# A change to a kernel

A Trainium2 kernel in raw Bass. Each change is traced through the code before it is run; then its result is given, and at the end why.

## The inputs

From the reference program:

~~~python
D_MODEL = 1024
BATCH = 1
SEQ = 256
DEPTH = 2
N_MIXERS = 2
N_EVEN = (DEPTH + 1) // 2
N_ODD = DEPTH // 2
N_MOD = 6
POOL_WINDOWS = (2, 4, 8, 16)
N_POOL_GROUPS = len(POOL_WINDOWS)
POOL_GROUP_DIM = D_MODEL // N_POOL_GROUPS
N_HEADS = 8
HEAD_DIM = D_MODEL // (2 * N_HEADS)
V_HEAD_DIM = 2 * HEAD_DIM
LAMBDA_VEC_INIT_STD = 0.1
N_BUCKETS = 32
MAX_DISTANCE = 128
Q_BLOCK = 128
D_FF = ((8 * D_MODEL // 3 + 255) // 256) * 256
N_EXPERTS = 8
TOP_K = 2
D_FF_EXPERT = 7 * D_MODEL // 2
EPS = 1e-6
kernel_name = "hybrid_pool_diffattn_moe_trunk"
_drawn_inputs = setup_inputs
def setup_inputs(seed: int = 0) -> dict:
    key = jax.random.key(seed)
    ks = jax.random.split(key, 17)
    f32 = jnp.float32
    D = D_MODEL
    nrm = lambda k, shape, fan_in: jax.random.normal(k, shape, f32) * (fan_in ** -0.5)
    return {
        "x": jax.random.normal(ks[0], (BATCH, SEQ, D), f32),
        "c": jax.random.normal(ks[1], (BATCH, D), f32),
        "w_mod": nrm(ks[2], (DEPTH, D, N_MOD * D), D) * 0.5,
        "b_mod": 0.01 * jax.random.normal(ks[3], (DEPTH, N_MOD * D), f32),
        "norm_g": 1.0 + 0.05 * jax.random.normal(ks[4], (DEPTH, 4, D), f32),
        "pool_w": nrm(ks[5], (N_EVEN, N_POOL_GROUPS, POOL_GROUP_DIM, POOL_GROUP_DIM), POOL_GROUP_DIM),
        "pool_scale": 1.0 + 0.1 * jax.random.normal(ks[6], (N_EVEN, D), f32),
        "w_qkv": nrm(ks[7], (N_ODD, D, 3 * D), D),
        "w_o": nrm(ks[8], (N_ODD, D, D), D),
        "subln_g": 1.0 + 0.05 * jax.random.normal(ks[9], (N_ODD, V_HEAD_DIM), f32),
        "lambda_vecs": LAMBDA_VEC_INIT_STD * jax.random.normal(ks[10], (N_ODD, 4, HEAD_DIM), f32),
        "rel_bias": 0.5 * jax.random.normal(ks[11], (N_BUCKETS, N_HEADS), f32),
        "ffn_w_gu": nrm(ks[12], (N_EVEN, D, 2 * D_FF), D),
        "ffn_w_down": nrm(ks[13], (N_EVEN, D_FF, D), D_FF),
        "w_router": nrm(ks[14], (N_ODD, D, N_EXPERTS), D),
        "moe_w_gu": nrm(ks[15], (N_ODD, N_EXPERTS, D, 2 * D_FF_EXPERT), D),
        "moe_w_down": nrm(ks[16], (N_ODD, N_EXPERTS, D_FF_EXPERT, D), D_FF_EXPERT),
    }
def setup_inputs(seed=0):
    import zlib
    import numpy as np
    out = dict(_drawn_inputs(seed))
    spreads = {}
    factors = {}
    for name, (base, spread) in spreads.items():
        noise = np.random.default_rng([zlib.crc32(name.encode()), seed]).standard_normal(out[name].shape)
        drawn = base * np.exp(spread * noise) if base else spread * noise
        out[name] = __import__('jax').numpy.asarray(drawn.astype(out[name].dtype))
    for name, factor in factors.items():
        out[name] = (out[name] * factor).astype(out[name].dtype)
    return out
~~~

## The kernel

This version passes the check below. Parts that the changes do not touch are left out, as marked.

~~~python
import math
from contextlib import ExitStack
import numpy as np
import concourse.bass as bass
from concourse import mybir
from concourse.alu_op_type import AluOpType as ALU
ACT = mybir.ActivationFunctionType
AX_X = mybir.AxisListType.X
F32 = mybir.dt.float32
F32R = mybir.dt.float32r
BF16 = mybir.dt.bfloat16
I32 = mybir.dt.int32
U32 = mybir.dt.uint32
P = 128
D = 1024
S = 256
T = S // P
KC = D // P
EPS = 1e-6
N_MOD = 6
WINDOWS = (2, 4, 8, 16)
NH = 8
# ... lines 23 to 26 left out
NE = 8
# ... lines 28 to 30 left out
RAW = 6
SPL = 3
UNIT = 2048
FC = 256
NCF = FF // FC
# ... lines 36 to 55 stand in the diff
    r, q, n = (v + (LOOP_TURNS - 1) * w for v, w in zip((r, q, n), (TURN_UNITS, 3 * LOOP_STEPS, TURN_MODS)))
    for s in range(LOOP_STEPS * LOOP_TURNS, NCF - 1):
        mods = TAIL_MODS[s - LOOP_STEPS * LOOP_TURNS]
        steps.append((s, r, q, mods, n))
# ... lines 60 to 63 left out
R_GROUP = [R_QKV + 2 * g + sum(len(m) for m in QKV_MODS[:g]) for g in range(6)]
R_WO, Q_WO = R_GROUP[5] + 2, Q_QKV + 12
R_MOE, Q_MOE = R_WO + 4, Q_WO + 4
STEP = 6
EXPERT_UNITS = STEP * NCE
# ... lines 69 to 80 stand in the diff
def shape_constants():
    consts = np.zeros((P, 5, P), np.float32)
    consts[:, 0] = np.eye(P)
    consts[:, 1] = 1.0
    consts[:, 2] = np.triu(np.ones((P, P)), 1)
# ... lines 86 to 106 left out
def build_trunk(nc, x, c, w_mod, b_mod, norm_g, pool_w, pool_scale, w_qkv, w_o, subln_g, lambda_vecs,
# ... lines 108 to 112 left out
    with ExitStack() as ctx:
        def sb(name, shape, dt=F32):
            return ctx.enter_context(nc.sbuf_tensor(name, shape, dt))
        def sem(name):
            return ctx.enter_context(nc.semaphore(name))
        def early(name, shape, dt=F32):
            return before_experts.enter_context(nc.sbuf_tensor(name, shape, dt))
        sb("pad0", [P, 32])
        raw = sb("raw", [P, RAW, UNIT])
        whi = sb("whi", [P, SPL, UNIT], F32R)
        wlo = sb("wlo", [P, SPL, UNIT], F32R)
        xs = sb("xs", [P, T, D])
        hs = sb("hs", [P, T, D])
        thi = sb("thi", [P, UNIT], F32R)
        tlo = sb("tlo", [P, UNIT], F32R)
        ahi = sb("ahi", [P, 512], F32R)
        alo = sb("alo", [P, 512], F32R)
        tmp = sb("tmp", [P, 2304])
        consts = sb("consts", [P, 5, P])
# ... lines 132 to 134 left out
        silu_c = sb("silu_c", [P, KC])
        ss = sb("ss", [P, 16])
        rstd = sb("rstd", [P, 16])
        minus_half = sb("minus_half", [P, 8])
# ... lines 139 to 143 left out
        numbers = sb("numbers", [P, 4])
        plan = sb("plan", [P, 4])
        slot_gate = sb("slot_gate", [P, 1])
# ... lines 147 to 152 stand in the diff
        ghi = thi[:, 0:D].rearrange("p (k s) -> p k s", k=KC)
        glo = tlo[:, 0:D].rearrange("p (k s) -> p k s", k=KC)
        sg = tmp[:, 0:512]
        actf = tmp[:, 512:1024]
        sel = tmp[:, 1024:1280].rearrange("p (t s) -> p t s", t=T)
# ... lines 158 to 163 left out
        oh = [rt[:, 64 + 16 * i:80 + 16 * i].rearrange("p (t e) -> p t e", t=T) for i in range(2)]
        mask = rt[:, 96:112].rearrange("p (t e) -> p t e", t=T)
        w2 = rt[:, 112:120]
# ... lines 167 to 173 stand in the diff
        ysb = early("ysb", [P, T, D])
        gain = early("gain", [P, 2, D])
        before_experts.close()
        whx0 = sb("whx0", [P, UNIT], F32R)
        wlx0 = sb("wlx0", [P, UNIT], F32R)
# ... lines 179 to 186 left out
        pool_m = scr[:, 0:4 * 384].rearrange("p (g s) -> p g s", g=4)
        poolw = scr[:, 1536:3584].rearrange("p (g c e) -> p g c e", g=4, c=2)
        onehot = scr[0:N_BUCKETS, 3584:3840]
        relb = scr[0:N_BUCKETS, 3840:3848]
        bias_row = scr[0:NH, 3848:3848 + S + P]
# ... lines 192 to 197 stand in the diff
        moe_out = scr[:, 2048:4096].rearrange("p (t d) -> p t d", t=T)
        y_e = scr[:, 4096:5120]
        hg = hs[:, 0, :]
        pooled_t = ysb[:, :, :].rearrange("p t (k s) -> p (t k) s", s=S)
        bias_t = ysb[:, :, :].rearrange("p t (k s) -> p (t k) s", s=S)
# ... lines 203 to 205 left out
        ps = ctx.enter_context(nc.psum_tensor("ps", [P, 8, 512], F32))
        def bank(b, n=512):
            return ps[:, b, 0:n]
        raw_loaded = [sem(f"raw_loaded{i}") for i in range(RAW)]
        hi_ready = sem("hi_ready")
        unit_done = sem("unit_done")
        unit_used = sem("unit_used")
        x_loaded = sem("x_loaded")
        c_loaded = sem("c_loaded")
        consts_loaded = sem("consts_loaded")
        pool_loaded = [sem(f"pool_loaded{i}") for i in range(2)]
        small_loaded = sem("small_loaded")
        lam_loaded = sem("lam_loaded")
        wr_loaded = sem("wr_loaded")
# ... lines 220 to 226 stand in the diff
        gemv = sem("gemv")
        row_ps = sem("row_ps")
        row_done = sem("row_done")
        shift_done = sem("shift_done")
        gated = sem("gated")
        scaled = sem("scaled")
        scale_folded = sem("scale_folded")
        ss_ready = sem("ss_ready")
        half_ready = sem("half_ready")
        ms_ready = sem("ms_ready")
        rstd_ready = sem("rstd_ready")
# ... lines 238 to 240 left out
        h_ready = sem("h_ready")
        ht_ps = sem("ht_ps")
        ht_hi = sem("ht_hi")
        ht_lo = sem("ht_lo")
        ht32_ready = sem("ht32_ready")
        x_done = sem("x_done")
# ... lines 247 to 256 left out
        pooled_ready = sem("pooled_ready")
        mix_ps = sem("mix_ps")
# ... lines 259 to 309 left out
        block = ctx.enter_context(nc.Block())
        @block.sync
        def _(sp):
# ... lines 313 to 319 stand in the diff
                    sp.dma_start(view, src).then_inc(raw_loaded[r % RAW], 16)
            def mod_unit(l, g, pair):
                def halves(dst):
                    for kk in range(2):
                        yield (dst[:, kk * D:(kk + 1) * D],
                               w_mod[l].rearrange("(p k) f -> p k f", k=KC)[:, pair * 2 + kk, g * D:(g + 1) * D])
                return halves
            def gu_unit(w, width, chunk, kh):
                def halves(dst):
                    v = dst.rearrange("p (k g j) -> p k g j", k=4, g=2)
                    src = w.rearrange("(k p) f -> p k f", p=P)
# ... lines 331 to 338 left out
            def col_unit(w, col, kh):
                def halves(dst):
                    v = dst.rearrange("p (k j) -> p k j", k=4)
                    src = w.rearrange("(k p) f -> p k f", p=P)
                    for i in range(2):
# ... lines 344 to 353 stand in the diff
            def ffn_step(s, r, mods, it=0):
                load(r, it * (TURN_UNITS // RAW), gu_unit(w_gu, FF, it * LOOP_STEPS + s + 1, 0))
                load(r + 1, it * (TURN_UNITS // RAW), gu_unit(w_gu, FF, it * LOOP_STEPS + s + 1, 1))
                for i, (l, g, pair) in enumerate(mods):
                    load(r + 2 + i, it * (TURN_UNITS // RAW), mod_unit(l, g, it * 2 + pair))
# ... lines 359 to 398 left out
            sp.wait_ge(route_ready, 1)
# ... lines 400 to 402 left out
            for t in range(T):
                sp.wait_ge(x_done, 3 * T + t + 1)
                sp.dma_start(out[0].rearrange("(t p) d -> p t d", p=P)[:, t, :], xs[:, t, :]).then_inc(stored, 16)
# ... lines 406 to 438 stand in the diff
            inverse_roots(0, 0)
            pool.wait_ge(scale_loaded, 16)
            pool.wait_ge(pool_loaded[1], 16)
            for ch in range(2):
                pool.tensor_tensor(poolw[:, :, ch, :], poolw[:, :, ch, :], rows[:, 6, :].rearrange("p (g e) -> p g e", g=4),
                                   ALU.mult).then_inc(scale_folded, 1)
            pool.dma_start(lamv, lambda_vecs[0].partition_broadcast(P)).then_inc(lam_loaded, 16)
            pool.dma_start(subln[:, :], subln_g[0, :].partition_broadcast(P)).then_inc(lam_loaded, 16)
            pool.dma_start(wr[:, :, :], w_router[0].rearrange("(k p) e -> p k e", p=P)).then_inc(wr_loaded, 16)
# ... lines 448 to 473 stand in the diff
                pool.wait_ge(omse_ready, half + 1)
# ... lines 475 to 482 stand in the diff
                pool.dma_start(acc[0:S, :].rearrange("(t p) d -> p t d", p=P), moe_out).then_inc(acc_cleared, 16)
                pool.dma_start(acc[S:S + P, :], moe_out[:, 0, :]).then_inc(acc_cleared, 16)
            inverse_roots(2, 2)
            inverse_roots(3, 0)
            pool.wait_ge(h_ready, 4 * T)
            pool.dma_start(h_dram.rearrange("(t p) d -> p t d", p=P), hs[:, :, :]).then_inc(h_stored, 16)
            pool.wait_ge(h_stored, 16)
            pool.wait_ge(acc_cleared, 64)
            def experts(ps_no):
# ... lines 492 to 515 left out
                pool.dma_start(dst, acc_dram[ps_no][0:S, :].rearrange("(t p) d -> p t d", p=P)).then_inc(acc_loaded, 16)
# ... lines 517 to 522 left out
        def _(act):
            def high(r, q, rounds=0, qo=0):
                act.wait_ge(raw_loaded[r % RAW], 32 * (r // RAW + 1) + 32 * rounds)
                if q >= SPL - 1:
                    act.wait_ge(unit_used, max(q - SPL + 1, 1) + qo)
                act.activation(whi[:, q % SPL, :], raw[:, r % RAW, :], ACT.Copy).then_inc(hi_ready, 1)
            def square_x(i):
                for t in range(T):
                    if i == 0:
                        act.wait_ge(x_loaded, 16)
                    else:
# ... lines 534 to 546 stand in the diff
            def finish_shift(l, g):
                act.wait_ge(row_ps, row_rank(l, g))
                b = ROW_BANK[l][g]
# ... lines 550 to 569 stand in the diff
                act.wait_ge(unit_used, 3 * s + 2 + it * 3 * LOOP_STEPS)
                b = 2 * (s % 2)
                act.activation(sg.rearrange("p (j s) -> p j s", j=2), ps[:, b:b + 2, 0:FC], ACT.Silu).then_inc(f_sg, 1)
                act.wait_ge(f_act, s + 1 + it * LOOP_STEPS)
                act.activation(ahi[:, :], actf, ACT.Copy).then_inc(f_ahi, 1)
# ... lines 575 to 598 left out
            def qkv_out(g):
                act.wait_ge(unit_used, Q_QKV + 2 * g + 2)
                src = ps[:, 4 + 2 * (g % 2):6 + 2 * (g % 2), :]
# ... lines 602 to 676 left out
            def experts(ps_no):
# ... lines 678 to 689 left out
                def expert(e, first, last):
# ... lines 691 to 714 left out
                    for b in range(2):
                        act.activation(y_e[:, 512 * b:512 * b + 512], bank(4 + b), ACT.Copy,
                                       scale=1.0 if last else slot_gate[:, 0:1]).then_inc(y_ready, 1)
# ... lines 718 to 739 left out
        def _(dve):
# ... lines 741 to 745 left out
            def low(r, q, rounds=0, qo=0):
                dve.wait_ge(hi_ready, q + 1 + qo)
                dve.tensor_tensor(wlo[:, q % SPL, :], raw[:, r % RAW, :], whi[:, q % SPL, :].bitcast(F32),
                                  ALU.subtract).then_inc(unit_done, 1)
            def low_from(dst, src, hi_part, sem_out):
                dve.tensor_tensor(dst, src, hi_part.bitcast(F32), ALU.subtract).then_inc(sem_out, 1)
            def gemv_unit(r, l, g, cols, n, rounds=0, ro=0, no=0):
                dve.wait_ge(raw_loaded[r % RAW], 32 * (r // RAW + 1) + 32 * rounds)
                row = rows[:, ROW[l][g], :]
                if n > 0:
                    dve.wait_ge(unit_done, r + ro)
                dve.scalar_tensor_tensor(row, raw[:, r % RAW, 0:D], cols(0), row, ALU.mult, ALU.add).then_inc(gemv, 1)
                dve.wait_ge(gemv, n + 1 + no)
                dve.scalar_tensor_tensor(row, raw[:, r % RAW, D:2 * D], cols(1), row, ALU.mult, ALU.add).then_inc(unit_done, 1)
            def gemv_units(r, mods, n):
                for i, (l, g, pair) in enumerate(mods):
# ... lines 762 to 774 stand in the diff
                        dve.tensor_tensor(row, src, gv, ALU.mult).then_inc(row_done, 1)
            def inverse_root(i, col):
# ... lines 777 to 814 stand in the diff
                    dve.scalar_tensor_tensor(xs[:, t, :], ysb[:, t, :], rs, xs[:, t, :], ALU.mult, ALU.add).then_inc(x_done, 1)
            def low_transposed(i):
# ... lines 817 to 844 stand in the diff
                if i:
                    dve.wait_ge(lam_prod, 1)
                dve.tensor_tensor_reduce(lamj, lamv[:, 2 * i, :], lamv[:, 2 * i + 1, :], 1.0, 0.0,
                                         ALU.mult, ALU.add, lam[:, i:i + 1]).then_inc(lam_prod, 1)
            dve.wait_ge(lam_exp, 1)
# ... lines 850 to 855 stand in the diff
                dve.wait_ge(f_sg, s + 1 + so)
                b = 2 * (s % 2)
                dve.tensor_tensor(actf.rearrange("p (j s) -> p j s", j=2), sg.rearrange("p (j s) -> p j s", j=2),
                                  ps[:, b:b + 2, FC:2 * FC], ALU.mult).then_inc(f_act, 1)
# ... lines 860 to 999 left out
            def experts(ps_no):
# ... lines 1001 to 1078 left out
                if ps_no == 0:
                    finish_rows(1, (5,))
                    dve.wait_ge(row_done, done_rank(1, 5))
# ... lines 1082 to 1097 left out
                dve.wait_ge(over_ready, 1)
                experts(1)
            gv = rows[:, ROW[1][5], :]
# ... lines 1101 to 1107 stand in the diff
                dve.scalar_tensor_tensor(xs[:, t, :], ysb[:, t, :], rs, xs[:, t, :], ALU.mult, ALU.add).then_inc(x_done, 1)
        @block.tensor
        def _(pe):
            def row_sum(l, g):
                for h in range(2):
                    mm = pe.matmul(bank(ROW_BANK[l][g] + h), ones, rows[:, ROW[l][g], h * 512:h * 512 + 512], start=True, stop=True)
                mm.then_inc(row_ps, 1)
            def transposes(done, heads=False):
                for b in range(4):
                    if heads:
                        pe.wait_ge(on_ready, 2 * b + 2)
                    for k in (2 * b, 2 * b + 1):
                        for t in range(T):
                            c0 = (k % 2) * S + t * P
                            mm = pe.transpose(ps[:, b, c0:c0 + P], hs[:, t, k * P:k * P + P], ident)
                    mm.then_inc(done, 1)
            def three(out, a_hi, a_lo, b_hi, b_lo, start, stop, check):
                pe.matmul(out, a_hi, b_hi, start=start, stop=False, skip_group_check=check)
                pe.matmul(out, a_hi, b_lo, start=False, stop=False, skip_group_check=check)
                return pe.matmul(out, a_lo, b_hi, start=False, stop=stop, skip_group_check=check)
            def zero_bank(b):
# ... lines 1129 to 1144 stand in the diff
                    for k in (2 * b, 2 * b + 1):
# ... lines 1146 to 1173 stand in the diff
                    sl = (q + kh) % SPL
# ... lines 1175 to 1181 stand in the diff
                                o = ps[:, 2 * (s % 2) + jj, g * S:g * S + S]
                                mm = three(o, whi[:, sl, c0:c0 + P], wlo[:, sl, c0:c0 + P], thi3[:, k, :], tlo3[:, k, :],
                                           k == 0 and g == 0, k == KC - 1 and g == 1, True)
                    mm.then_inc(unit_used, 1)
            def ffn_down(s, r, q, it=0, last=False):
                pe.wait_ge(f_alo, s + 1 + it * LOOP_STEPS)
                pe.wait_ge(unit_done, r + 1 + it * TURN_UNITS)
                sl = q % SPL
                for jj in range(2):
                    for t in range(T):
                        a = slice(jj * S + t * P, jj * S + t * P + P)
                        for half in range(2):
                            w = slice(jj * D + half * 512, jj * D + half * 512 + 512)
                            mm = three(bank(4 + 2 * t + half), ahi[:, a], alo[:, a], whi[:, sl, w], wlo[:, sl, w],
                                       False, last and jj == 1, True)
                mm.then_inc(unit_used, 1)
            ffn_gate_up(0, R_FFN, 0, first=True)
            pe.wait_ge(zeros_ready, 1)
            pe.wait_ge(x_done, T)
# ... lines 1201 to 1438 left out
    consts, pool_m, onehot = shape_constants()
# ... lines 1440 to 1451 left out
~~~

## The check

Each version is built for the chip and then run in the instruction-level simulator with its race detector on. The run must end, and the outputs must be finite and agree with the reference within bounds. A version can fail by a data race, a semaphore race, a deadlock, NaN or inf, wrong values, a read of memory that it has not written, or a refusal by the build. The simulator fills memory that was never written with NaN and refuses most reads of bytes that still belong to an earlier tile.

## Change 1, to the kernel above

~~~diff
--- before.py
+++ after.py
@@ -36,20 +36,26 @@
 FCE = 512
 NCE = FE // FCE
 MRING = 6
-MIXER_MODS = [(0, g, pair) for pair in range(4) for g in range(3)]
-FFN_MODS = [(0, g, pair) for pair in range(4) for g in (3, 4)]
+HEAD = [(1, 0), (2, 0), (1, 1), (1, 2), (2, 1), (1, 3), (0, 0), (0, 1), (2, 2), (0, 2),
+        (0, 3), (2, 3), (4, 0), (3, 0), (4, 1), (3, 1), (4, 2), (3, 2), (4, 3), (3, 3)]
+ON_PE = (2, 3)
+def head_rank(r):
+    return sum((g in ON_PE) == (HEAD[r][0] in ON_PE) for g, _ in HEAD[:r + 1])
+PE_HEAD = sum(g in ON_PE for g, _ in HEAD)
+DVE_HEAD = len(HEAD) - PE_HEAD
+GATE_USED = max(head_rank(r) for r, (g, _) in enumerate(HEAD) if g == 2)
 LOOP_STEPS = 4
 LOOP_MODS = [[(1, 0, 0), (1, 1, 0)], [(1, 2, 0)], [(1, 0, 1), (1, 1, 1)], [(1, 2, 1)]]
 LOOP_TURNS = (NCF - 1) // LOOP_STEPS
 TAIL_MODS = [[(0, 5, 0), (0, 5, 1), (0, 5, 2)], [(0, 5, 3), (1, 3, 0), (1, 3, 1)]]
 QKV_MODS = [[(1, 3, 2), (1, 3, 3)], [(1, 4, 0), (1, 4, 1)], [(1, 4, 2), (1, 4, 3)], [(1, 5, 0), (1, 5, 1)],
             [(1, 5, 2), (1, 5, 3)], []]
-R_FFN, Q_FFN = len(MIXER_MODS) + len(FFN_MODS), 0
+R_FFN, Q_FFN = len(HEAD), 0
 TURN_MODS = sum(len(m) for m in LOOP_MODS)
 TURN_UNITS = 3 * LOOP_STEPS + TURN_MODS
 assert TURN_UNITS % RAW == 0 and 3 * LOOP_STEPS % SPL == 0
 def ffn_steps():
-    r, q, n, steps = R_FFN + 2, 2, R_FFN, []
+    r, q, n, steps = R_FFN + 2, 2, DVE_HEAD, []
     for s in range(LOOP_STEPS):
         steps.append((s, r, q, LOOP_MODS[s], n))
         r, q, n = r + 3 + len(LOOP_MODS[s]), q + 3, n + len(LOOP_MODS[s])
@@ -69,12 +75,14 @@
 PRE = 4
 assert EXPERT_UNITS % RAW == 0 and EXPERT_UNITS % MRING == 0
 ROW = [[0, 1, 2, 3, 4, 5], [6, 0, 1, 2, 3, 4]]
-ROW_ORDER = [[1, 0, 2, 4, 3, 5], [1, 0, 2, 3, 4, 5]]
-ROW_BANK = [[4, 6, 6, 0, 2, 2], [2, 0, 0, 2, 0, 6]]
+ROW_ORDER = [[2, 5], [1, 0, 2, 3, 4, 5]]
+ROW_BANK = [[None, None, 0, None, None, 2], [2, 0, 0, 2, 0, 6]]
 ROW_GAIN = {1: 0, 2: 1, 4: 2, 5: 3}
+def gain_loads(i):
+    return 16 * (i // 2 if i % 2 else i // 2 - 1)
 SCATTER = ((0, 0, 0), (0, 1, 1), (1, 0, 7), (1, 1, 6))
 def row_rank(l, g):
-    return 6 * l + ROW_ORDER[l].index(g) + 1
+    return sum(len(order) for order in ROW_ORDER[:l]) + ROW_ORDER[l].index(g)
 def done_rank(l, g):
     return sum((b % 3 == 0) == (g % 3 == 0)
                for a in range(l + 1) for b in ROW_ORDER[a] if row_rank(a, b) <= row_rank(l, g))
@@ -147,6 +155,8 @@
         from_token = sb("from_token", [P, 1], I32)
         to_token = sb("to_token", [P, 1], I32)
         flag = sb("flag", [P, 1], I32)
+        cols = sb("cols", [P, 8, KC])
+        modc = sb("modc", [P, 5, KC])
         ident, ones, before, slots, reverse = (consts[:, i, :] for i in range(5))
         thi3 = thi[:, :].rearrange("p (k s) -> p k s", k=KC)
         tlo3 = tlo[:, :].rearrange("p (k s) -> p k s", k=KC)
@@ -167,7 +177,7 @@
         cnt = rt[:, 120:124]
         diff = rt[:, 124:126]
         top_idx = sb("top_idx", [P, T, 8], U32)
-        sb("pad1", [P, 16])
+        sb("pad1", [P, 56])
         before_experts = ExitStack()
         rows = early("rows", [P, 7, D])
         scr = early("scr", [P, 6 * D])
@@ -192,6 +202,10 @@
         lamv = scr[:, 4352:4608].rearrange("p (v d) -> p v d", v=4)
         lamj = scr[:, 4608:4672]
         bias_rev = scr[:, 4096:6144].rearrange("p (h k) -> p h k", h=NH)
+        mcol = scr[0:8 * KC, 4672:4672 + P]
+        shift_row = scr[0:1, 4800:4800 + D]
+        silu_b = gain[:, 0, :].rearrange("p (k m) -> p k m", k=KC)
+        hv = tmp[:, 0:UNIT]
         qk_t = scr[:, 0:4096].rearrange("p (m s) -> p m s", m=2 * NH)
         vs = scr[:, 4096:6144].rearrange("p (t e) -> p t e", t=T)
         ht32 = scr[:, 0:2048].rearrange("p (k s) -> p k s", k=KC)
@@ -220,7 +234,19 @@
         scale_loaded = sem("scale_loaded")
         gain_loaded = [sem(f"gain_loaded{i}") for i in range(2)]
         bmod_loaded = [sem(f"bmod_loaded{i}") for i in range(4)]
-        mixer_rows_zeroed = sem("mixer_rows_zeroed")
+        first_gain_loaded = sem("first_gain_loaded")
+        mcol_loaded = sem("mcol_loaded")
+        cols_ps = sem("cols_ps")
+        cols_ready = sem("cols_ready")
+        silu_spread = sem("silu_spread")
+        pe_used = sem("pe_used")
+        shift_copied = sem("shift_copied")
+        col_ps = sem("col_ps")
+        col_step = sem("col_step")
+        col_ready = sem("col_ready")
+        m1_ps = sem("m1_ps")
+        pooled_done = sem("pooled_done")
+        ht_v = sem("ht_v")
         rows_zeroed = sem("rows_zeroed")
         zeros_ready = sem("zeros_ready")
         silu_ready = sem("silu_ready")
@@ -313,7 +339,11 @@
             def load(r, rounds, halves):
                 if 3 <= r < RAW:
                     sp.wait_ge(raw_loaded[r - 3], 32)
-                if r >= RAW:
+                if RAW <= r < R_FFN + 2 and HEAD[r - RAW][0] in ON_PE:
+                    sp.wait_ge(pe_used, head_rank(r - RAW))
+                elif RAW <= r < R_FFN + 2:
+                    sp.wait_ge(unit_done, head_rank(r - RAW))
+                elif r >= RAW:
                     sp.wait_ge(unit_done, r - RAW + 1 + rounds * RAW)
                 dst = raw[:, r % RAW, :]
                 for view, src in halves(dst):
@@ -344,10 +374,16 @@
                         yield v[:, 2 * i:2 * i + 2, :], src[:, kh * 4 + 2 * i:kh * 4 + 2 * i + 2, col:col + 512]
                 return halves
             sp.dma_start(silu_c[:, :], c.rearrange("a (p k) -> (a p) k", k=KC)).then_inc(c_loaded, 16)
-            for r, mod in enumerate(MIXER_MODS + FFN_MODS):
-                load(r, 0, mod_unit(*mod))
-                if r == RAW + 2:
+            for r, (g, pair) in enumerate(HEAD):
+                load(r, 0, mod_unit(0, g, pair))
+                if r == 5:
                     sp.dma_start(xs[:, :, :], x[0].rearrange("(t p) d -> p t d", p=P)).then_inc(x_loaded, 16)
+                    sp.dma_start(pool_m, pool_in.rearrange("p (g s) -> p g s", g=4)).then_inc(pool_loaded[0], 16)
+                if r == 9:
+                    sp.dma_start(poolw, pool_w[0].rearrange("g (c p) e -> p g c e", p=P)).then_inc(pool_loaded[1], 16)
+                    sp.dma_start(rows[:, 6, :], pool_scale[0, :].partition_broadcast(P)).then_inc(scale_loaded, 16)
+                if r == 11:
+                    sp.dma_start(gain[:, 1, :], norm_g[0, 1, :].partition_broadcast(P)).then_inc(first_gain_loaded, 16)
             w_gu, w_dn = ffn_w_gu[0], ffn_w_down[0]
             load(R_FFN, 0, gu_unit(w_gu, FF, 0, 0))
             load(R_FFN + 1, 0, gu_unit(w_gu, FF, 0, 1))
@@ -406,33 +442,28 @@
             sp.wait_ge(stored, 16 * T)
         @block.gpsimd
         def _(pool):
+            pool.dma_start(mcol[0:6 * KC, :], b_mod[0, :].rearrange("(r j) -> r j", j=P)).then_inc(mcol_loaded, 16)
+            for i in range(2):
+                pool.dma_start(mcol[(6 + i) * KC:(7 + i) * KC, :],
+                               norm_g[0, 2 * i, :].rearrange("(r j) -> r j", j=P)).then_inc(mcol_loaded, 16)
+            pool.dma_start(consts[:, :, :], consts_in[:, 0:5 * P].rearrange("p (i s) -> p i s", i=5)).then_inc(consts_loaded, 16)
+            pool.dma_start(rows[0:1, 2, :], b_mod[0:1, 2 * D:3 * D]).then_inc(bmod_loaded[0], 16)
             pool.dma_start(relb, rel_bias).then_inc(small_loaded, 16)
             pool.dma_start(onehot, onehot_in).then_inc(small_loaded, 16)
-            pool.wait_ge(mixer_rows_zeroed, 1)
-            pool.dma_start(rows[0:1, 0:3, :], b_mod[0:1, 0:3 * D].rearrange("a (g d) -> a g d", d=D)).then_inc(bmod_loaded[0], 16)
             pool.memset(bias_row[:, S:S + P], NEG).then_inc(dist_ready, 1)
-            pool.dma_start(consts[:, :, :], consts_in[:, 0:5 * P].rearrange("p (i s) -> p i s", i=5)).then_inc(consts_loaded, 16)
-            pool.memset(rows[:, 3:6, :], 0.0).then_inc(rows_zeroed, 1)
+            pool.memset(minus_half[:, :], -0.5).then_inc(half_ready, 1)
+            pool.memset(rows[:, 5, :], 0.0).then_inc(rows_zeroed, 1)
             pool.memset(zeros[:, :], 0.0).then_inc(zeros_ready, 1)
-            pool.memset(minus_half[:, :], -0.5).then_inc(half_ready, 1)
-            def load_gain(i):
+            pool.wait_ge(rows_zeroed, 1)
+            pool.dma_start(rows[0:1, 5, :], b_mod[0:1, 5 * D:6 * D]).then_inc(bmod_loaded[1], 16)
+            def next_gain(i, before):
+                pool.wait_ge(row_done, done_rank(*before))
                 pool.dma_start(gain[:, i % 2, :], norm_g[i // 4, i % 4, :].partition_broadcast(P)).then_inc(gain_loaded[i % 2], 16)
-            def next_gain(i):
-                l, j = divmod(i - 2, 4)
-                pool.wait_ge(row_done, done_rank(l, (1, 2, 4, 5)[j]))
-                load_gain(i)
-            pool.wait_ge(unit_done, 3)
-            load_gain(0)
-            pool.wait_ge(unit_done, 7)
-            pool.wait_ge(rows_zeroed, 1)
-            pool.dma_start(rows[0:1, 3:6, :], b_mod[0:1, 3 * D:6 * D].rearrange("a (g d) -> a g d", d=D)).then_inc(bmod_loaded[1], 16)
-            load_gain(1)
-            pool.dma_start(pool_m, pool_in.rearrange("p (g s) -> p g s", g=4)).then_inc(pool_loaded[0], 16)
-            pool.dma_start(poolw, pool_w[0].rearrange("g (c p) e -> p g c e", p=P)).then_inc(pool_loaded[1], 16)
-            pool.dma_start(rows[:, 6, :], pool_scale[0, :].partition_broadcast(P)).then_inc(scale_loaded, 16)
             def inverse_roots(i, col):
                 for t in range(T):
                     cc = 4 * i + col + t
+                    pool.wait_ge(ss_ready, cc + 1)
+                    pool.tensor_scalar(ss[:, cc:cc + 1], ss[:, cc:cc + 1], EPS, None, ALU.add).then_inc(ms_ready, 1)
                     pool.wait_ge(ms_ready, cc + 1)
                     pool.tensor_tensor(rstd[:, cc:cc + 1], ss[:, cc:cc + 1], minus_half[:, 0:1], ALU.pow).then_inc(rstd_ready, 1)
             pool.wait_ge(half_ready, 1)
@@ -448,26 +479,24 @@
             pool.dma_start(numbers[:, 0:3], consts_in[:, 5 * P:5 * P + 3]).then_inc(wr_loaded, 16)
             pool.wait_ge(dist_ready, 2)
             pool.dma_start(bias_dram, bias_row).then_inc(dist_stored, 16)
-            next_gain(2)
-            next_gain(3)
+            next_gain(3, (0, 2))
             inverse_roots(0, 2)
-            pool.wait_ge(x_done, T)
+            inverse_roots(1, 0)
             pool.memset(rows[:, 0:3, :], 0.0).then_inc(rows_zeroed, 1)
             pool.memset(rows[:, 6, :], 0.0).then_inc(rows_zeroed, 1)
             pool.wait_ge(rows_zeroed, 3)
             pool.dma_start(rows[0:1, 0:3, :], b_mod[1:2, D:4 * D].rearrange("a (g d) -> a g d", d=D)).then_inc(bmod_loaded[2], 16)
             pool.dma_start(rows[0:1, 6, :], b_mod[1:2, 0:D]).then_inc(bmod_loaded[2], 16)
-            inverse_roots(1, 0)
-            pool.wait_ge(h_ready, 2 * T)
+            pool.wait_ge(col_ps, 3)
             pool.memset(rows[:, 3:5, :], 0.0).then_inc(rows_zeroed, 1)
             pool.wait_ge(rows_zeroed, 4)
             pool.dma_start(rows[0:1, 3:5, :], b_mod[1:2, 4 * D:6 * D].rearrange("a (g d) -> a g d", d=D)).then_inc(bmod_loaded[3], 16)
-            next_gain(4)
+            next_gain(4, (0, 2))
             pool.wait_ge(dist_stored, 16)
             pool.wait_ge(lam_prod, 2)
             pool.dma_start(bias_rev, bass.AP(tensor=bias_dram.tensor, offset=0,
                                              ap=[(1, P), (S + P, NH), (1, S)])).then_inc(bias_loaded, 16)
-            next_gain(5)
+            next_gain(5, (0, 5))
             inverse_roots(1, 2)
             inverse_roots(2, 0)
             for half in range(2):
@@ -475,8 +504,8 @@
                 o4 = oss[:, half * 4:half * 4 + 4, :].rearrange("p h t -> p (h t)")
                 pool.tensor_tensor(o4, o4, minus_half[:, :], ALU.pow).then_inc(orstd_ready, 1)
             pool.wait_ge(o_ps, NH)
-            next_gain(6)
-            next_gain(7)
+            next_gain(6, (1, 1))
+            next_gain(7, (1, 2))
             pool.memset(moe_out, 0.0).then_inc(moe_cleared, 1)
             pool.wait_ge(moe_cleared, 1)
             for acc in acc_dram:
@@ -534,13 +563,19 @@
                         act.wait_ge(x_done, T * (i - 1) + t + 1)
                     act.activation(ysb[:, t, :], xs[:, t, :], ACT.Square, scale=D ** -0.5,
                                    accum_out=ss[:, 4 * i + t:4 * i + t + 1]).then_inc(ss_ready, 1)
+            def normalize(i):
+                for t in range(T):
+                    act.wait_ge(rstd_ready, 4 * i + t + 1)
+                    act.activation(hs[:, t, :], xs[:, t, :], ACT.Copy, scale=rstd[:, 4 * i + t:4 * i + t + 1]).then_inc(h_ready, 1)
             def high_transposed(i):
                 for b in range(4):
                     act.wait_ge(ht_ps, 4 * (i - 1) + b + 1)
                     act.activation(thi[:, 512 * b:512 * b + 512], bank(b), ACT.Copy).then_inc(ht_hi, 1)
             def square_y(i):
                 for t in range(T):
-                    if t:
+                    if i == 0:
+                        act.wait_ge(mix_ps, t + 1)
+                    elif t:
                         act.wait_ge(gated, 2 * i + 1)
                     act.activation(hs[:, t, :].rearrange("p (h d) -> p h d", h=2), ps[:, 4 + 2 * t:6 + 2 * t, :],
                                    ACT.Square, scale=D ** -0.5, accum_out=ss[:, 4 * i + 2 + t:4 * i + 3 + t]).then_inc(ss_ready, 1)
@@ -550,20 +585,41 @@
                 act.copy(rows[:, ROW[l][g], :].rearrange("p (h d) -> p h d", h=2), ps[:, b:b + 2, :]).then_inc(shift_done, 1)
             act.wait_ge(c_loaded, 16)
             act.activation(silu_c[:, :], silu_c[:, :], ACT.Silu).then_inc(silu_ready, 1)
+            act.wait_ge(silu_ready, 1)
+            act.copy(silu_b, silu_c[:, :].unsqueeze(2).to_broadcast([P, KC, P])).then_inc(silu_spread, 1)
+            act.wait_ge(cols_ps, 1)
+            act.copy(cols[:, :, :], ps[:, 6, 0:8 * KC].rearrange("p (i k) -> p i k", k=KC)).then_inc(cols_ready, 1)
             act.wait_ge(dist_ps, 1)
             act.activation(bias_row[:, 0:S], ps[0:NH, 5, 0:S], ACT.Copy, scale=HD ** 0.5).then_inc(dist_ready, 1)
             square_x(0)
-            finish_shift(0, 0)
+            normalize(0)
+            act.wait_ge(col_ready, 1)
             for b in range(4):
                 act.wait_ge(pooled_ps, b + 1)
-                act.copy(pooled_t[:, 2 * b:2 * b + 2, :], bank(b).rearrange("p (k s) -> p k s", k=2)).then_inc(pooled_ready, 1)
-            act.wait_ge(mix_ps, 1)
+                for k in (2 * b, 2 * b + 1):
+                    act.activation(pooled_t[:, k, :], ps[:, 4 + b, (k % 2) * S:(k % 2) * S + S], ACT.Copy,
+                                   scale=modc[:, 0, k:k + 1]).then_inc(pooled_ready, 1)
             square_y(0)
+            square_x(1)
+            normalize(1)
+            act.wait_ge(pe_used, PE_HEAD)
+            act.copy(shift_row.rearrange("p (h d) -> p h d", h=2), ps[0:1, 2:4, :]).then_inc(shift_copied, 1)
             high(R_FFN, 0)
-            square_x(1)
-            finish_shift(0, 3)
+            def modulate(b):
+                act.wait_ge(ht_ps, b + 1)
+                for k in (2 * b, 2 * b + 1):
+                    act.activation(hv[:, k * S:k * S + S], ps[:, 4 + b, (k % 2) * S:(k % 2) * S + S], ACT.Identity,
+                                   scale=modc[:, 2, k:k + 1], bias=modc[:, 3, k:k + 1]).then_inc(ht_v, 1)
+            def high_modulated(b):
+                act.wait_ge(ht_v, 2 * b + 2)
+                act.activation(thi[:, 512 * b:512 * b + 512], hv[:, 512 * b:512 * b + 512], ACT.Copy).then_inc(ht_hi, 1)
+            act.wait_ge(unit_done, R_FFN)
+            modulate(0)
+            for b in range(1, 4):
+                modulate(b)
+                high_modulated(b - 1)
+            high_modulated(3)
             high(R_FFN + 1, 1)
-            high_transposed(1)
             act.wait_ge(lam_prod, 2)
             act.activation(lam[:, 2:4], lam[:, 0:2], ACT.Exp).then_inc(lam_exp, 1)
             def ffn_act(s, it=0):
@@ -762,13 +818,18 @@
                     gemv_unit(r + i, l, g, lambda kk: silu_c[:, 2 * pair + kk:2 * pair + kk + 1], n + i)
             def finish_rows(l, groups):
                 for g in groups:
-                    dve.wait_ge(row_ps, row_rank(l, g))
+                    if (l, g) == (0, 2):
+                        dve.wait_ge(pe_used, GATE_USED)
+                        dve.wait_ge(first_gain_loaded, 16)
+                    else:
+                        dve.wait_ge(row_ps, row_rank(l, g))
                     b = ROW_BANK[l][g]
                     src = ps[:, b:b + 2, :]
                     row = rows[:, ROW[l][g], :].rearrange("p (h d) -> p h d", h=2)
                     i = 4 * l + ROW_GAIN[g]
                     gv = gain[:, i % 2, :].rearrange("p (h d) -> p h d", h=2)
-                    dve.wait_ge(gain_loaded[i % 2], 16 * (i // 2 + 1))
+                    if i > 1:
+                        dve.wait_ge(gain_loaded[i % 2], gain_loads(i))
                     if g % 3 == 1:
                         dve.scalar_tensor_tensor(row, src, 1.0, gv, ALU.add, ALU.mult).then_inc(row_done, 1)
                     else:
@@ -777,38 +838,29 @@
                 cc = 4 * i + col
                 dve.wait_ge(rstd_ready, cc + 1)
                 return rstd[:, cc:cc + 1]
-            def add_eps(i, col, tiles=range(T)):
-                for t in tiles:
-                    cc = 4 * i + col + t
-                    dve.wait_ge(ss_ready, cc + 1)
-                    dve.tensor_scalar(ss[:, cc:cc + 1], ss[:, cc:cc + 1], EPS, None, ALU.add).then_inc(ms_ready, 1)
             def modulated(i):
                 l, g = divmod(i, 2)
                 dve.wait_ge(row_done, done_rank(l, 3 * g + 1))
                 for t in range(T):
-                    if i:
-                        dve.wait_ge(x_done, T * (i - 1) + t + 1)
-                    else:
-                        dve.wait_ge(x_loaded, 16)
+                    dve.wait_ge(x_done, T * (i - 1) + t + 1)
                     dve.tensor_tensor(hs[:, t, :], xs[:, t, :], rows[:, ROW[l][3 * g + 1], :], ALU.mult).then_inc(scaled, 1)
-                    if i:
-                        add_eps(i, 0, [t])
                 dve.wait_ge(shift_done, done_rank(l, 3 * g))
                 for t in range(T):
                     rs = inverse_root(i, t)
-                    dve.wait_ge(scaled, T * i + t + 1)
+                    dve.wait_ge(scaled, T * (i - 2) + t + 1)
                     dve.scalar_tensor_tensor(hs[:, t, :], hs[:, t, :], rs, rows[:, ROW[l][3 * g], :],
                                              ALU.mult, ALU.add).then_inc(h_ready, 1)
             def residual(i):
                 l, g = divmod(i, 2)
                 gv = rows[:, ROW[l][3 * g + 2], :].rearrange("p (h d) -> p h d", h=2)
                 dve.wait_ge(row_done, done_rank(l, 3 * g + 2))
-                for t in (1, 0):
-                    if t == 0:
+                for t in (1, 0) if i else (0, 1):
+                    if i == 0:
+                        dve.wait_ge(mix_ps, t + 1)
+                    elif t == 0:
                         dve.wait_ge(ss_ready, 4 * i + 3)
                     dve.tensor_tensor(ysb[:, t, :].rearrange("p (h d) -> p h d", h=2), ps[:, 4 + 2 * t:6 + 2 * t, :], gv,
                                       ALU.mult).then_inc(gated, 1)
-                add_eps(i, 2)
                 for t in range(T):
                     rs = inverse_root(i, 2 + t)
                     dve.wait_ge(gated, T * (i + 1))
@@ -817,28 +869,57 @@
                 for b in range(4):
                     dve.wait_ge(ht_hi, 4 * (i - 1) + b + 1)
                     low_from(tlo[:, 512 * b:512 * b + 512], bank(b), thi[:, 512 * b:512 * b + 512], ht_lo)
-            dve.memset(rows[:, 0:3, :], 0.0).then_inc(mixer_rows_zeroed, 1)
+            def head_units(g):
+                for r, (row_g, pair) in enumerate(HEAD):
+                    if row_g != g:
+                        continue
+                    n = head_rank(r)
+                    row = rows[:, ROW[0][g], :]
+                    dve.wait_ge(raw_loaded[r % RAW], 32 * (r // RAW + 1))
+                    if pair:
+                        dve.wait_ge(unit_done, n - 1)
+                        dve.scalar_tensor_tensor(row, raw[:, r % RAW, 0:D], silu_c[:, 2 * pair:2 * pair + 1], row,
+                                                 ALU.mult, ALU.add).then_inc(gemv, 1)
+                    else:
+                        dve.tensor_scalar(row, raw[:, r % RAW, 0:D], silu_c[:, 0:1], None, ALU.mult).then_inc(gemv, 1)
+                    dve.wait_ge(gemv, n)
+                    dve.scalar_tensor_tensor(row, raw[:, r % RAW, D:2 * D], silu_c[:, 2 * pair + 1:2 * pair + 2], row,
+                                             ALU.mult, ALU.add).then_inc(unit_done, 1)
+                    yield r
+            def scale_columns(i, n, src):
+                dve.wait_ge(col_ps, n)
+                dve.scalar_tensor_tensor(modc[:, 4, :], src, 1.0, cols[:, 3 * i + 1, :], ALU.add, ALU.add).then_inc(col_step, 1)
+                dve.wait_ge(col_step, i + 1)
+                return dve.tensor_tensor(modc[:, 2 * i, :], modc[:, 4, :], cols[:, 6 + i, :], ALU.mult)
             dve.wait_ge(silu_ready, 1)
-            def ffn_mods(pair):
-                r = len(MIXER_MODS) + 2 * pair
-                gemv_units(r, FFN_MODS[2 * pair:2 * pair + 2], r)
-            dve.wait_ge(bmod_loaded[0], 16)
-            gemv_units(0, MIXER_MODS, 0)
-            add_eps(0, 0)
-            finish_rows(0, (1,))
-            modulated(0)
-            dve.wait_ge(bmod_loaded[1], 16)
-            ffn_mods(0)
+            for _ in head_units(1):
+                pass
+            dve.wait_ge(cols_ready, 1)
+            scale_columns(0, 1, ps[:, 7, 0:KC]).then_inc(col_ready, 1)
+            for _ in head_units(0):
+                pass
+            dve.wait_ge(col_ps, 2)
+            dve.tensor_tensor(modc[:, 1, :], ps[:, 7, KC:2 * KC], cols[:, 0, :], ALU.add).then_inc(col_ready, 1)
+            dve.wait_ge(col_ready, 2)
+            dve.wait_ge(m1_ps, 1)
+            for k in range(KC):
+                dve.wait_ge(pooled_ready, k + 1)
+                g = k // 2
+                dve.scalar_tensor_tensor(pooled_t[:, k, :], ps[:, 2 + g // 2, (g % 2) * S:(g % 2) * S + S], modc[:, 1, k:k + 1],
+                                         pooled_t[:, k, :], ALU.mult, ALU.add).then_inc(pooled_done, 1)
             finish_rows(0, (2,))
-            ffn_mods(1)
-            ffn_mods(2)
-            dve.wait_ge(mix_ps, 1)
+            units = head_units(4)
+            next(units)
             residual(0)
-            ffn_mods(3)
-            finish_rows(0, (4,))
-            modulated(1)
+            for _ in units:
+                pass
+            scale_columns(1, 3, ps[:, 0, 0:KC])
+            dve.wait_ge(col_ps, 4)
+            dve.tensor_tensor(modc[:, 3, :], ps[:, 0, KC:2 * KC], cols[:, 3, :], ALU.add).then_inc(unit_done, PE_HEAD)
             low(R_FFN, 0)
-            low_transposed(1)
+            for b in range(4):
+                dve.wait_ge(ht_hi, b + 1)
+                low_from(tlo[:, 512 * b:512 * b + 512], hv[:, 512 * b:512 * b + 512], thi[:, 512 * b:512 * b + 512], ht_lo)
             low(R_FFN + 1, 1)
             dve.wait_ge(lam_loaded, 32)
             for i in range(2):
@@ -850,6 +931,7 @@
             link(dve.tensor_tensor(lam[:, 0:1], lam[:, 3:4], lam[:, 2:3], ALU.subtract))
             link(dve.tensor_scalar(lam[:, 0:1], lam[:, 0:1], -LAMBDA_INIT, None, ALU.add))
             link(dve.tensor_scalar(subln[:, :], subln[:, :], 1.0 - LAMBDA_INIT, None, ALU.mult))
+            dve.wait_ge(bmod_loaded[1], 16)
             dve.wait_ge(bmod_loaded[2], 32)
             dve.wait_ge(bmod_loaded[3], 16)
             def ffn_act(s, so=0):
@@ -1101,7 +1183,6 @@
             dve.wait_ge(row_done, done_rank(1, 5))
             for t in range(T):
                 dve.tensor_tensor(ysb[:, t, :], moe_out[:, t, :], gv, ALU.mult).then_inc(gated, 1)
-            add_eps(3, 2)
             for t in range(T):
                 rs = inverse_root(3, 2 + t)
                 dve.wait_ge(gated, T * 3 + t + 1)
@@ -1129,16 +1210,52 @@
                 for h in range(4):
                     pe.matmul(ps[:, b, h * P:h * P + P], zeros[:, :], zeros[:, :], start=(h == 0), stop=False,
                               skip_group_check=True)
+            gate_units = [r for r, (g, _) in enumerate(HEAD) if g == 2]
+            shift_units = [r for r, (g, _) in enumerate(HEAD) if g == 3]
+            def gate_unit(r):
+                pe.wait_ge(raw_loaded[r % RAW], 32 * (r // RAW + 1))
+                pair = HEAD[r][1]
+                for kk in range(2):
+                    for h in range(2):
+                        mm = pe.matmul(bank(ROW_BANK[0][2] + h), silu_b[:, 2 * pair + kk, :],
+                                       raw[:, r % RAW, kk * D + h * 512:kk * D + h * 512 + 512],
+                                       start=(pair == 0 and kk == 0), stop=(pair == 3 and kk == 1))
+                mm.then_inc(pe_used, 1)
+            def shift_unit(r):
+                pe.wait_ge(raw_loaded[r % RAW], 32 * (r // RAW + 1))
+                pair = HEAD[r][1]
+                for kk in range(2):
+                    k = 2 * pair + kk
+                    for h in range(2):
+                        mm = pe.matmul(ps[0:1, 2 + h, :], silu_c[:, k:k + 1],
+                                       raw[:, r % RAW, kk * D + h * 512:kk * D + h * 512 + 512],
+                                       start=(k == 0), stop=(k == KC - 1))
+                mm.then_inc(pe_used, 1)
+            def column_sums(g, out):
+                for k in range(KC):
+                    mm = pe.matmul(out[:, k:k + 1], rows[:, ROW[0][g], k * P:k * P + P], ones[:, 0:1], start=True, stop=True)
+                mm.then_inc(col_ps, 1)
+            pe.wait_ge(silu_spread, 1)
+            gate_unit(gate_units[0])
             pe.wait_ge(consts_loaded, 16)
+            pe.wait_ge(mcol_loaded, 48)
+            pe.transpose(ps[:, 6, 0:8 * KC], mcol, ident[0:8 * KC, 0:8 * KC]).then_inc(cols_ps, 1)
             pe.wait_ge(small_loaded, 32)
             pe.matmul(ps[0:NH, 5, 0:S], relb, onehot, start=True, stop=True).then_inc(dist_ps, 1)
-            pe.wait_ge(unit_done, len(MIXER_MODS))
+            pe.wait_ge(bmod_loaded[0], 16)
+            for h in range(2):
+                pe.matmul(bank(ROW_BANK[0][2] + h), ones[0:1, :], rows[0:1, 2, h * 512:h * 512 + 512], start=False, stop=False)
+            gate_unit(gate_units[1])
+            pe.wait_ge(unit_done, 4)
+            column_sums(1, ps[:, 7, 0:KC])
+            pe.wait_ge(pool_loaded[0], 16)
+            for g in range(4):
+                b, c0 = 2 + g // 2, (g % 2) * S
+                pe.matmul(ps[:, b, c0:c0 + S], ones, pool_m[:, g, 0:S], start=(g % 2 == 0), stop=False, skip_group_check=True)
+                mm = pe.matmul(ps[:, b, c0 + P:c0 + S], ones, pool_m[:, g, S:S + P], start=False, stop=True, skip_group_check=True)
+            mm.then_inc(m1_ps, 1)
             pe.wait_ge(dist_ready, 2)
-            row_sum(0, 1)
-            row_sum(0, 0)
-            pe.wait_ge(row_done, done_rank(0, 1))
-            row_sum(0, 2)
-            pe.wait_ge(pool_loaded[0], 16)
+            pe.wait_ge(col_ready, 1)
             pe.wait_ge(h_ready, T)
             for b in range(4):
                 for t in range(T):
@@ -1146,28 +1263,44 @@
                         c0 = (k % 2) * S
                         g = k // 2
                         if t == 0:
-                            mm = pe.matmul(ps[:, b, c0:c0 + S], hs[:, 0, k * P:k * P + P], pool_m[:, g, 0:S],
+                            mm = pe.matmul(ps[:, 4 + b, c0:c0 + S], hs[:, 0, k * P:k * P + P], pool_m[:, g, 0:S],
                                            start=(k % 2 == 0), stop=False, skip_group_check=True)
                         else:
-                            mm = pe.matmul(ps[:, b, c0 + P:c0 + S], hs[:, 1, k * P:k * P + P], pool_m[:, g, S:S + P],
+                            mm = pe.matmul(ps[:, 4 + b, c0 + P:c0 + S], hs[:, 1, k * P:k * P + P], pool_m[:, g, S:S + P],
                                            start=False, stop=True, skip_group_check=True)
                 mm.then_inc(pooled_ps, 1)
-            pe.wait_ge(pooled_ready, 4)
-            pe.wait_ge(row_done, done_rank(0, 2))
-            pe.wait_ge(shift_done, done_rank(0, 0))
+            gate_unit(gate_units[2])
+            pe.wait_ge(unit_done, 8)
+            pe.wait_ge(pooled_ready, KC)
+            column_sums(0, ps[:, 7, KC:2 * KC])
+            gate_unit(gate_units[3])
             pe.wait_ge(scale_folded, 2)
             for t in range(T):
                 for g in range(4):
+                    pe.wait_ge(pooled_done, 2 * g + 2)
                     for k in range(2):
                         mm = pe.matmul(ps[:, 4 + 2 * t + g // 2, (g % 2) * FC:(g % 2) * FC + FC],
                                        pooled_t[:, 2 * g + k, t * P:t * P + P], poolw[:, g, k, :],
                                        start=(g % 2 == 0 and k == 0), stop=(k == 1), skip_group_check=True)
-            mm.then_inc(mix_ps, 1)
-            pe.wait_ge(unit_done, R_FFN)
-            for g in (4, 3):
-                row_sum(0, g)
-            pe.wait_ge(h_ready, 2 * T)
-            transposes(ht_ps)
+                mm.then_inc(mix_ps, 1)
+            for r in shift_units[:-1]:
+                shift_unit(r)
+            shift_unit(shift_units[-1])
+            for t in range(T):
+                pe.wait_ge(h_ready, T + t + 1)
+                for b in range(4):
+                    for k in (2 * b, 2 * b + 1):
+                        c0 = (k % 2) * S + t * P
+                        mm = pe.transpose(ps[:, 4 + b, c0:c0 + P], hs[:, t, k * P:k * P + P], ident)
+                    if t:
+                        mm.then_inc(ht_ps, 1)
+            pe.wait_ge(unit_done, DVE_HEAD)
+            pe.wait_ge(row_done, done_rank(0, 2))
+            column_sums(4, ps[:, 0, 0:KC])
+            pe.wait_ge(shift_copied, 1)
+            for k in range(KC):
+                mm = pe.matmul(ps[:, 0, KC + k:KC + k + 1], shift_row[:, k * P:k * P + P], ones[0:1, 0:1], start=True, stop=True)
+            mm.then_inc(col_ps, 1)
             def ffn_gate_up(s, r, q, it=0, first=False):
                 for kh in range(2):
                     pe.wait_ge(unit_done, r + kh + 1 + it * TURN_UNITS)
@@ -1175,7 +1308,7 @@
                     for kk in range(4):
                         k = 4 * kh + kk
                         if first and k % 2 == 0:
-                            pe.wait_ge(ht_lo, max(k // 2 + 1, 2))
+                            pe.wait_ge(ht_lo, k // 2 + 1)
                         for jj in range(2):
                             for g in range(2):
                                 c0 = kk * 512 + g * FC + jj * P
~~~

### Trace

1. The hunks in order.
 - Constants: `HEAD` (20 units) replaces the mixer and FFN mod lists. Groups 2 and 3 go to the PE, so PE_HEAD = 8, DVE_HEAD = 12, R_FFN = 20.
 - `ROW_ORDER`, `ROW_BANK`, `gain_loads` and `row_rank` are recounted for layer 0.
 - New SBUF `cols` and `modc`. New views `mcol` and `shift_row` in `scr`, `silu_b` in `gain[:, 0]`, `hv` in `tmp`. New semaphores.
 - SP: `load` waits on `pe_used` or `unit_done`. The x, pool, scale and gain loads move to SP.
 - Pool: `mcol` loads, EPS added in `inverse_roots`, gain loads retimed.
 - ACT: `silu_b`, `cols`, `normalize`, scaled `pooled_t`, changed `square_y(0)`, `shift_row`, `modulate`.
 - DVE: `head_units`, `scale_columns`, pooled shift, changed `residual`.
 - PE: gate and shift matmuls, `column_sums`, the pool sums `m1`, and `mix_ps` raised once per t.

2. Raw ring. Load r = 6 waits `unit_done` >= 1 for HEAD[0] = (1,0). Load r = 7 waits `pe_used` >= 1 for (2,0). Load r = 10 waits `pe_used` >= 2 for HEAD[4] = (2,1). Load r = 21 waits `pe_used` >= `head_rank(15)` = 6 for (3,1). From r = 22 the wait is `unit_done` >= 17. DVE gives 12, then `then_inc(unit_done, PE_HEAD)` makes 20 in one step, after `col_ps` >= 4, which the PE raises behind all shift units. Every slot is free when refilled.
 The step of 8 differs from the usual compute increment of 1. The quick reference of the Trainium skill says compute semaphores go by 1, and no printed line shows whether the builder enforces that. It remains a doubt.

3. Row counts. `row_rank(0,2)` = 0, since that row no longer raises `row_ps`. `row_rank(0,5)` = 1 and `row_rank(1,1)` = 2. `done_rank(0,2)` = 1, (0,5) = 2, (1,1) = 3, and (1,0) counts 1 on `shift_done`, with layer 0's shifts gone. Gains: i = 3 waits 16 on slot 1, i = 4 waits 16 on slot 0, i = 5 waits 32, i = 6 waits 32, i = 7 waits 48. These match the `next_gain` order 3, 4, 5, 6, 7, because gain 1 has `first_gain_loaded`. Closed.

4. Columns. `mcol` has 64 rows, written by three DMAs (`mcol_loaded` 48). The transpose gives `cols[p, i, k]` = b_mod[i*1024 + 128k + p], with the norm gains at i = 6, 7. ACT reads bank 6 after `cols_ps`. The PE reuses bank 6 for pooling only after `col_ready` >= 1, which DVE raises after `cols_ready`. Bank 5 is guarded by `dist_ready` 2, bank 7 by `col_ready` 1. Closed.

5. Could `bias_rev` (scr 4096:6144) overwrite `mcol` or `shift_row` while needed? Its DMA waits `lam_prod` 2, which DVE raises after `col_ps` >= 4, by when the PE has read `shift_row`. `silu_b` is overwritten by `next_gain(4, (0, 2))`, after `row_done` 1 and so after `pe_used` >= 4. Closed.

6. Gate in banks 0 and 1. `start` falls only on pair 0, kk 0 of each bank. The bias matmul and pairs 1 to 3 add to it. The PSUM page of the Trainium skill confines `first_mm` clearing to its own bank, so starts elsewhere do not disturb the open groups. In banks 2 and 3 the odd g of `m1` starts in columns whose bits the even g cleared, so it overwrites. Closed.

7. Root chain. Pool waits `ss_ready` cc+1, adds EPS, waits `ms_ready` cc+1, then does the pow. `square_x(0)` gives 1, 2; `square_y(0)` gives 3, 4; `square_x(1)` gives 5, 6. Pool takes (0,0), (0,2), (1,0) in that order. Closed.

8. Can the PE reach the mix? `unit_done` 4 comes from r = 0, 2, 3, 5. `h_ready` 2 comes from `normalize(0)`. `unit_done` 8 comes from r = 6, 7, 9, 10, and gate unit r = 11 reuses slot 5 after `unit_done` 4. `scale_folded` 2 follows SP's loads at r = 9. `pooled_done` follows `col_ps` 2 and `m1_ps` 1, both raised earlier. No cycle stands before the mix.

9. Now `mix_ps` is raised per t:
 `for t in range(T): ... mm.then_inc(mix_ps, 1)`.
 For t = 0 the output is banks 4, 5; for t = 1 banks 6, 7. Its stationary operand is `pooled_t[:, 2 * g + k, t * P:t * P + P]`, for all eight values 0 to 7 in each t.
 `pooled_t = ysb[:, :, :].rearrange("p t (k s) -> p (t k) s", s=S)`, with D = 1024 and S = 256, so four k per ysb tile. `pooled_t[:, 0:4, :]` is exactly `ysb[:, 0, :]`.
 On DVE, `residual(0)` now runs t = 0 first: `dve.wait_ge(mix_ps, t + 1)` passes at 1, then it writes `ysb[:, t, :]` whole, all 1024 columns of tile 0.
 Does anything hold that write until the t = 1 matmuls have read columns 128:256 of k = 0 to 3? After the pooled shift, DVE's earlier waits are `pe_used` 4 (gate units, before the mix), `first_gain_loaded`, a raw load and `gemv` in `next(units)`, and `row_done` 1. None covers t = 1. The t = 1 matmuls g = 0, 1 come after the increment and read `ysb[:, 0, 128:256]`, `[384:512]` and so on. This is an unordered SBUF write against a PE read, inside the same instructions' footprint on every schedule.

10. The same point in PSUM. ACT's `square_y(0)` at t = 0 waits `mix_ps` >= 1 and reads `ps[:, 4:6, :]`. DVE's `residual(0)` at t = 0 waits `mix_ps` >= 1 and reads `ps[:, 4:6, :]`. Formerly DVE took t = 1 first, held t = 0 for `ss_ready` 4*i+3, and ACT held t = 1 for `gated`. Both guards are now in branches skipped when i is 0.
 Does another wait separate them? ACT has none on `gated` here, and DVE has none on `ss_ready`; `inverse_root` waits for `rstd_ready`, after both gate products. At t = 1 both wait for 2 and share banks 6, 7 likewise. The PSUM page says two engines on one bank and quadrant collide, reads against reads included. So a bank conflict is also unguarded.

11. Rest, briefly. The transposes into banks 4 to 7 wait `h_ready` 3, 4, which follow `x_done` and so DVE's reads; ACT's own reads precede them. `column_sums(4)` into bank 0 waits `row_done` 1. `hv` is 2048 columns of `tmp`'s 2304, and `sg` and `actf` first overwrite it behind PE work that needs `ht_lo`. `ht_lo` now waits k//2+1, with per-block `thi` and `tlo` ready.

12. Weighing. The count of 8 on one increment is a possible build objection, resting on no printed line. Two unordered accesses are certain: DVE's write of `ysb[:, 0, :]` under the t = 1 mix matmuls, and ACT and DVE reading banks 4, 5 off the same `mix_ps` value. Nothing before them hangs. The forecast is a data race at the first residual.

Verdict before the run: it fails with a data race (chance of passing: 4 in 100).

### Result

The version failed with a data race.

~~~text
RaceCondition: Single-core race (core 0)
WRITE(ysb) without proper synchronization with prior op READ(ysb) which is PE instruction #69, but this WRITE is only synchronized with PE instructions through #68.
Prior Instruction I-5908 :  PE Matmult wait:S[pooled_done]>=2 out=[dt.float32@ps_set+3072:[[4096, 128], [1, 256]]] in=[dt.float32@scr_set+1536:[[6144, 128], [1, 256]], dt.float32@ysb_set+128:[[2048, 128], [1, 128]]] start_tensor_calc=True stop_tensor_calc=False tile_size=(128, 128) tile_position=(0, 0) 
Current Instruction I-4010 : DVE TensorTensor wait:S[mix_ps]>=1 out=[dt.float32@ysb_set:[[2048, 128], [1, 1024]]] in=[dt.float32@ps_set+2048:[[4096, 128], [1, 1024]], dt.float32@rows_set+2048:[[7168, 128], [1, 1024]]] op=AluOpType.mult  update:S[gated]++1
~~~

## Trying a fix

Step 9 found it: PE #69 is the t = 1, g = 0, k = 0 matmul, output `ps_set+3072` (bank 6), operand `ysb_set+128`; I-4010 writes `ysb_set` after `mix_ps` >= 1. Step 10's bank sharing needs mending too. Restoring tile order and both cross-guards cures both.

~~~diff
--- before.py
+++ after.py
@@ -576,5 +576,5 @@
                     if i == 0:
                         act.wait_ge(mix_ps, t + 1)
-                    elif t:
+                    if t:
                         act.wait_ge(gated, 2 * i + 1)
                     act.activation(hs[:, t, :].rearrange("p (h d) -> p h d", h=2), ps[:, 4 + 2 * t:6 + 2 * t, :],
@@ -855,8 +855,8 @@
                 gv = rows[:, ROW[l][3 * g + 2], :].rearrange("p (h d) -> p h d", h=2)
                 dve.wait_ge(row_done, done_rank(l, 3 * g + 2))
-                for t in (1, 0) if i else (0, 1):
+                for t in (1, 0):
                     if i == 0:
-                        dve.wait_ge(mix_ps, t + 1)
-                    elif t == 0:
+                        dve.wait_ge(mix_ps, T)
+                    if t == 0:
                         dve.wait_ge(ss_ready, 4 * i + 3)
                     dve.tensor_tensor(ysb[:, t, :].rearrange("p (h d) -> p h d", h=2), ps[:, 4 + 2 * t:6 + 2 * t, :], gv,
~~~

DVE now writes `ysb` only after `mix_ps` >= 2, behind every mix read. ACT squares banks 4, 5 while DVE takes 6, 7; DVE's t = 0 waits `ss_ready` >= 3 and ACT's t = 1 waits `gated` >= 1. The counts agree: two increments precede on `ss_ready`, none on `gated`. DVE's t = 1 product and ACT's t = 0 square wait here only for the PE's `mix_ps`, so no cycle forms. A later race in the modulation or first FFN step, hidden so far, is the main risk. Chance of passing: 80 in 100.

The patched version failed with a data race.

~~~text
PsumBankConflict: PSUM bank conflict (core 0): DVE READ(ps) and the earlier PE WRITE(ps) both use PSUM bank 0, partitions 0-31, and nothing orders them: the earlier instruction is PE instruction #124 and engine DVE is only synchronized with PE instructions through #116. Two engines may not access one 2048-byte PSUM bank within the same 32-partition quadrant at the same time, reads included and whether or not their bytes overlap (here partitions 0-127 on PE and 0-127 on DVE): the bank is one single-ported RAM per partition and the hardware does not arbitrate. On trn2 the NEFF runs to completion and NRT reports TRAINIUM_NC_ERROR_TYPE_PSUM_COLLISION (NRT_EXEC_COMPLETED_WITH_ERR, code 1004), a colliding read can return corrupted data and a colliding Activation or DVE write is mostly dropped; measured for every pairing of a PE write, an Activation read or write and a DVE read or write in one block, clean across quadrants and across banks. Order the two with a semaphore wait, or put them on different banks. (neuron-cc's scheduler fences such pairs, in a pass concourse does not run; Tile se
~~~

### A second try, on top of the first

The first fault is gone and the run now shows one that it hid. The cut message pairs a DVE read of bank 0 with PE write #124; DVE has synchronized only through #116. Only `scale_columns(1, 3, ps[:, 0, 0:KC])` fits: it waits for `col_ps` >= 3, raised by the last matmul of `column_sums(4)`. The eight matmuls into `ps[:, 0, KC + k:KC + k + 1]` follow, 116 + 8 = 124, and raise `col_ps` to 4. They wait for `shift_copied`, which ACT raises, not for DVE's read. The columns differ but the bank is one. The read must follow all eight, so its wait becomes 4; a PE wait would need a further semaphore. At the other printed bank reuses, `col_ready`, `pooled_ready`, `pooled_done` and `row_done` stand between reader and writer.

~~~diff
--- before.py
+++ after.py
@@ -914,5 +914,5 @@
             for _ in units:
                 pass
-            scale_columns(1, 3, ps[:, 0, 0:KC])
+            scale_columns(1, 4, ps[:, 0, 0:KC])
             dve.wait_ge(col_ps, 4)
             dve.tensor_tensor(modc[:, 3, :], ps[:, 0, KC:2 * KC], cols[:, 3, :], ALU.add).then_inc(unit_done, PE_HEAD)
~~~

`col_ps` reaches 4 behind #124, so both DVE reads of bank 0 follow every write there; the next PE write waits for `unit_done` 21, after them. No cycle: the fourth increment needs `pe_used` 8, `shift_copied`, `unit_done` 12 and `row_done` 1, none of which waits for this read, and Pool's wait stays at 3. A further hidden race in `modulate` or the later FFN and layer 1 counts remains possible, partly behind left-out lines. Chance of passing: 80 in 100.

The patched version passed the check.

The pass confirms both waits together. `col_ps` >= 4 cures the bank 0 fault, and DVE's sum no longer overlaps PE's shift columns. The first try gives up DVE's early t = 0 product but keeps ACT's early square; its ACT hunk was not tested alone. The patched version was not run on a chip. "a PE wait would need a further semaphore" is false: `scale_columns` already raises `col_step` to 2 after its read. So a PE wait for `col_step` >= 2 before the eight matmuls could order the pair as well. The second try's list of guards at the other bank reuses is also short: `dist_ready` guards bank 5, and `h_ready` guards the transposes into banks 4 to 7.

## Why change 1 failed

The first fault falls under the rule its message applies: a write by one engine must be synchronized with another engine's earlier reads of the same bytes. Before the change, the single `mix_ps` increment behind both tiles protected `ysb`.

The second message gives the other rule: two engines may not access one PSUM bank in the same 32-partition quadrant at once, whether or not their bytes overlap.

A chip is exposed too: the Trainium skill's overview says engines synchronize only through semaphores and calls unsynced access a real hazard.

The trace in hindsight. The forecast was right, and step 9 decided it. Recounted: 12 + 8 = 20 on `unit_done`, ring waits 1, 1, 2, 6, 17, gain waits 16, 16, 32, 32, 48. A clause of step 1 is false, and nothing rests on it: the x load was on SP already and only comes earlier, and of the gain loads only gain 1's moves there. Step 2's doubt about an increment of `PE_HEAD` is settled for the check, since the patched version keeps it; a chip is not run.

Step 10's ACT and DVE reads of banks 4 to 7 are unordered in the code of the failing version, though no run reported them; the patched version orders them through `gated` and `ss_ready`.

Step 11 followed bank 0 only as far as the wait on `row_done` 1. It left out DVE's read after `col_ps` 3, beside PE matmuls held only by `shift_copied`, which became the second failure.

To carry over. When one completion semaphore is split into per-tile steps, check every buffer the consumer writes at the first step, through all its views, against what the later steps still read. Check also that no engine released by one step reads or writes a PSUM bank while another engine may still access the same 32-partition quadrant of it, even at other columns.
